# A change to a kernel

A Trainium2 kernel in Tile for eight cores. Each change is traced through the code before it is run; then its result is given, and at the end why.

## The inputs

From the reference program:

~~~python
D_MODEL = 1024
BATCH = 1
SEQ = 256
DEPTH = 2
N_MIXERS = 2
N_CONV_LAYERS = (DEPTH + 1) // 2
N_ATTN_LAYERS = DEPTH // 2
N_HEADS = 16
HEAD_DIM = D_MODEL // N_HEADS
MOBA_BLOCK = 256
MOBA_TOP_K = 3
Q_CHUNK = 64
CONV_WIDTH = 31
D_FF = 4 * D_MODEL
N_MOD = 6
EPS = 1e-6
kernel_name = "hybrid_conv_moba_adaln_trunk"
_drawn_inputs = setup_float32
def setup_float32(seed: int = 0) -> dict:
    key = jax.random.key(0)
    ks = iter(jax.random.split(key, 32))
    nrm = lambda shape, s: jax.random.normal(next(ks), shape, jnp.float32) * s
    D = D_MODEL
    return {
        "x": nrm((BATCH, SEQ, D), 1.0),
        "c": nrm((BATCH, D), 1.0),
        "ada_w": nrm((DEPTH, D, N_MOD * D), 0.5 * D ** -0.5),
        "ada_b": nrm((DEPTH, N_MOD * D), 0.02),
        "mix_norm_g": 1.0 + nrm((DEPTH, D), 0.1),
        "mlp_norm_g": 1.0 + nrm((DEPTH, D), 0.1),
        "conv_w_in": nrm((N_CONV_LAYERS, D, 2 * D), D ** -0.5),
        "conv_b_in": nrm((N_CONV_LAYERS, 2 * D), 0.02),
        "conv_dw": nrm((N_CONV_LAYERS, CONV_WIDTH, D), CONV_WIDTH ** -0.5),
        "conv_dw_b": nrm((N_CONV_LAYERS, D), 0.02),
        "conv_ln_g": 1.0 + nrm((N_CONV_LAYERS, D), 0.1),
        "conv_ln_b": nrm((N_CONV_LAYERS, D), 0.02),
        "conv_w_out": nrm((N_CONV_LAYERS, D, D), D ** -0.5),
        "conv_b_out": nrm((N_CONV_LAYERS, D), 0.02),
        "attn_w_qkv": nrm((N_ATTN_LAYERS, D, 3 * D), D ** -0.5),
        "attn_q_norm_g": 1.0 + nrm((N_ATTN_LAYERS, HEAD_DIM), 0.1),
        "attn_k_norm_g": 1.0 + nrm((N_ATTN_LAYERS, HEAD_DIM), 0.1),
        "attn_w_o": nrm((N_ATTN_LAYERS, D, D), D ** -0.5),
        "mlp_w1": nrm((DEPTH, D, D_FF), D ** -0.5),
        "mlp_w2": nrm((DEPTH, D_FF, D), D_FF ** -0.5),
    }
def setup_float32(seed=0):
    import zlib
    import numpy as np
    out = dict(_drawn_inputs(seed))
    spreads = {}
    factors = {'conv_b_in': 8.0,
     'conv_dw_b': 7.632,
     'conv_ln_b': 8.0,
     'conv_b_out': 8.0,
     'attn_q_norm_g': 8.0,
     'attn_k_norm_g': 6.435}
    for name, (base, spread) in spreads.items():
        noise = np.random.default_rng([zlib.crc32(name.encode()), seed]).standard_normal(out[name].shape)
        drawn = base * np.exp(spread * noise) if base else spread * noise
        out[name] = __import__('jax').numpy.asarray(drawn.astype(out[name].dtype))
    for name, factor in factors.items():
        out[name] = (out[name] * factor).astype(out[name].dtype)
    return out
def setup_inputs():
    return {k: jnp.asarray(v).astype(jnp.bfloat16) for k, v in setup_float32(0).items()}
~~~

## The kernel

This version passes the check below. Lines that stand in the diff are not repeated here, as marked.

~~~python
import numpy as np
import ml_dtypes
import concourse.bass as bass
from concourse import mybir
from concourse.masks import make_identity
BF = mybir.dt.bfloat16
F32 = mybir.dt.float32
ALL = ("core_a", "core_b", "hbm")
A = mybir.ActivationFunctionType
OP = mybir.AluOpType
AX = mybir.AxisListType
ET = mybir.EngineType
G8 = [list(range(8))]
EPS = 1e-6
def input_shard_spec():
    return {
        "c": (None, ALL),
        "ada_w": (None, ALL, None),
        "conv_dw": (None, None, ALL),
        "conv_dw_b": (None, ALL),
        "mlp_w1": (None, None, ALL),
        "mlp_w2": (None, ALL, None),
    }
def _alibi_rows():
    slopes = (2.0 ** (-8.0 * np.arange(1, 17) / 16)).astype(np.float32)
    full = slopes[:, None] * np.arange(256, dtype=np.float32)[None, :]
    parts, rest = [], full.copy()
    for _ in range(3):
        h = rest.astype(ml_dtypes.bfloat16)
        parts.append(h)
        rest = rest - h.astype(np.float32)
    rows = np.stack(parts, 0)
    return np.concatenate([rows[:, :, 0:128], rows], axis=2).reshape(3, 16 * 384)
def kernel(tc, ins, outs):
    nc = tc.nc
    P = 128
    with tc.sbuf_pool(name="sb", bufs=1) as sb, tc.psum_pool(name="psp", bufs=1) as psp:
        with tc.manual_schedule(engines={ET.SP, ET.PE, ET.DVE, ET.Activation, ET.Pool}):
            _emit(tc, nc, ins, outs, sb, psp, P)
def _emit(tc, nc, ins, outs, sb, psp, P):
    V, S, T, G = nc.vector, nc.scalar, nc.tensor, nc.gpsimd
    def tile(shape, dt, name, tag=None):
        return sb.tile(shape, dt, name=name, tag=tag or name)
    cnt = [0]
    def psum(shape, dt, tag):
        cnt[0] += 1
        return psp.tile(shape, dt, tag=tag, name=f"{tag}_{cnt[0]}")
    def exchange(pieces):
        with tc.collective(replica_groups=G8, shared_outs=[d for d, _, _, _ in pieces], sems=len(pieces)) as cc:
            incs = []
            for i, (d, s_, p, kind) in enumerate(pieces):
                incs.append(cc.remote_dma_broadcast_einops(d, s_, remote_sem=cc.sems[i], **{kind: p}))
            for i, (d, _, _, _) in enumerate(pieces):
                cc.wait_inc(cc.sems[i], incs[i], acquire=[d])
    def gate(loads, ev):
        for ld in loads:
# ... lines 57 to 87 stand in the diff
    G.dma_start(out=vb[8:16, :], in_=kp("conv_ln_b"))
    G.dma_start(out=vb[16:24, :], in_=kp("conv_b_out"))
    G.dma_start(out=vb[24:40, :], in_=kp("mlp_norm_g"))
    for i, nme in enumerate(("attn_q_norm_g", "attn_k_norm_g")):
        G.dma_start(out=vb[40 + i:41 + i, :].rearrange("o (h d) -> o h d", h=2), in_=ins[nme][:].unsqueeze(1).to_broadcast([1, 2, 64]))
    cmask = tile([P, P], BF, "cmask")
    G.memset(cmask[:], 0.0)
    G.affine_select(out=cmask[:], in_=cmask[:], compare_op=OP.is_ge, fill=-1e30, base=0,
                    pattern=[[-1, P]], channel_multiplier=1)
    plus8 = tile([P, 96], F32, "plus8")
    V.memset(plus8[:], 0.0)
    for c0 in (8, 32, 56, 80):
        V.memset(plus8[:, c0:c0 + 8], 0.125)
    ones = tile([P, 256], BF, "ones")
    V.memset(ones[:], 1.0)
    onesm = tile([P, P], BF, "onesm")
    V.memset(onesm[:], 1.0 / 1024)
    bones = tile([P, P], BF, "bones")
    V.memset(bones[:], 0.0)
    V.memset(bones[0:64, 0:64], 1.0 / 64)
    V.memset(bones[64:128, 64:128], 1.0 / 64)
    epst = tile([P, 1], F32, "epst")
    V.memset(epst[:], EPS)
    upad = tile([P, 286], BF, "upad")
    V.memset(upad[:, 0:30], 0.0)
    ones3 = tile([3, P], BF, "ones3")
    V.memset(ones3[:], 1.0)
    identf = tile([P, P], F32, "identf")
    V.tensor_copy(out=identf[:], in_=ident[:])
    pw = psum([P, 512], F32, "pW")
    def warm(n):
        for _ in range(n):
            T.matmul(pw[:, 0:256], lhsT=ident[:], rhs=ones[:], start=True, stop=True)
# ... lines 121 to 126 stand in the diff
    table(LNEXP)
    pva = psum([P, 1024], BF, "pA")
    T.transpose(pva[:, 0:112], va[:], ident[0:112, 0:112])
    vac = tile([P, 112], F32, "vac")
    V.tensor_copy(out=vac[:], in_=pva[:, 0:112])
    ab8 = tile([P, 96], F32, "ab8")
    V.scalar_tensor_tensor(out=ab8[:], in0=vac[:, 0:96], scalar=0.125, in1=plus8[:], op0=OP.mult, op1=OP.add)
    mixg = lambda l: vac[:, 96 + l * 8:104 + l * 8]
    pvd = psum([P, 1024], BF, "pB")
    T.transpose(pvd[:, 0:32], vd[:], ident[0:32, 0:32])
    dwc = tile([P, 32], BF, "dwc")
# ... lines 138 to 169 stand in the diff
    kb = tile([3, 768], BF, "kb")
    alibi_d = nc.inline_tensor(_alibi_rows(), name="alibi_rows")
    nc.sync.dma_start(out=kb[:], in_=alibi_d[:, bass.ds(pid * 768, 768)])
# ... lines 173 to 180 stand in the diff
            T.transpose(ptx[k // 4][:, k % 4, t * P:(t + 1) * P], xt[:, t, k * P:(k + 1) * P], ident[:])
    sq = tile([P, 3, 1024], BF, "sqx")
    ssx = tile([P, 3], F32, "ssx")
    rsx = tile([P, 2], F32, "rsx")
    S.activation(out=sq[:, 0, :], in_=xt[:, 0, :], func=A.Square, accum_out=ssx[:, 0:1])
    V.scalar_tensor_tensor(out=sq[:, 1, 0:512], in0=xt[:, 1, 512:1024], scalar=1.0, in1=xt[:, 1, 512:1024], op0=OP.mult, op1=OP.mult, accum_out=ssx[:, 2:3])
    S.activation(out=sq[:, 2, 0:512], in_=xt[:, 1, 0:512], func=A.Square, accum_out=ssx[:, 1:2])
    mods_sum("a")
    amul0 = tile([P, 8], F32, "amul0")
    V.tensor_tensor(out=amul0[:], in0=mod(0, 1), in1=mixg(0), op=OP.mult)
    shb0 = tile([P, 8], BF, "shb0")
    V.tensor_copy(out=shb0[:], in_=mod(0, 0))
    h0 = tile([P, 8, 256], BF, "h0")
    def evac0(k, eng):
        pt = ptx[k // 4][:, k % 4, :]
        if eng is V:
            V.tensor_scalar(out=h0[:, k, :], in0=pt, scalar1=amul0[:, k:k + 1], scalar2=None, op0=OP.mult)
        else:
            S.activation(out=h0[:, k, :], in_=pt, func=A.Copy, scale=amul0[:, k:k + 1])
# ... lines 200 to 210 stand in the diff
    for h in (1, 0):
        if h == 0:
            pg = psum([P, 512], F32, "pF")
            for k in range(8):
                T.matmul(pg[:, 0:256], lhsT=wci[:, k, 1, :], rhs=h0[:, k, :], start=k == 0, stop=k == 7)
            prs = psum([P, 512], F32, "pC")
            for t in range(2):
                T.matmul(prs[:, t * P:(t + 1) * P], lhsT=rsx[:, t:t + 1].to_broadcast([P, P]), rhs=identf[:], start=True, stop=True)
        for k in range(8):
            T.matmul(pcs[:, h:h + 1], lhsT=wci[:, k, h, :], rhs=shb0[:, k:k + 1], start=k == 0, stop=k == 7)
    bi = tile([P, 2], F32, "bi")
    V.tensor_copy(out=bi[:], in_=pvi[:, 0:2])
    cin = tile([P, 2], F32, "cin")
    V.tensor_tensor(out=cin[:, 1:2], in0=pcs[:, 1:2], in1=bi[:, 1:2], op=OP.add)
    rsb0 = tile([P, 256], F32, "rsb0")
    S.copy(out=rsb0[:], in_=prs[:, 0:256])
    pa = psum([P, 512], F32, "pG")
    for k in range(8):
        T.matmul(pa[:, 0:256], lhsT=wci[:, k, 0, :], rhs=h0[:, k, :], start=k == 0, stop=k == 7)
    gs = tile([P, 256], F32, "gs")
    V.tensor_tensor(out=gs[:], in0=pg[:, 0:256], in1=rsb0[:], op=OP.mult)
    sg = tile([P, 256], F32, "sg")
# ... lines 233 to 253 stand in the diff
    V.tensor_copy(out=vbc[:], in_=pvb[:, 0:42])
    lng, lnb, bout = vbc[:, 0:8], vbc[:, 8:16], vbc[:, 16:24]
    mlpg = lambda l: vbc[:, 24 + l * 8:32 + l * 8]
    pxo = psum([P, 8, 32], BF, "pB")
    for k in range(8):
        T.transpose(pxo[:, k, :], xo[:, k * P:(k + 1) * P], ident[0:32, 0:32])
    xres = tile([P, 8, 32], F32, "xres")
# ... lines 261 to 280 stand in the diff
    V.tensor_tensor(out=var[:], in0=psq[:, 0:32], in1=msq[:], op=OP.subtract)
    V.tensor_scalar(out=var[:], in0=var[:], scalar1=0.0, scalar2=None, op0=OP.max)
# ... lines 283 to 290 stand in the diff
    V.tensor_tensor(out=z[:], in0=z[:], in1=cb(lnb), op=OP.add)
    vv = tile([P, 8, 32], BF, "vv")
    S.activation(out=vv[:], in_=z[:], func=A.Silu)
    table(LNEXP)
    def proj_norm(w, rhs, xb, g1, amul, nm, exch):
        g1A = tile([P, 8], F32, "g1A" + nm)
        V.tensor_tensor(out=g1A[:], in0=g1, in1=amul, op=OP.mult)
        xbA = tile([P, 8, 32], F32, "xbA" + nm)
        V.tensor_tensor(out=xbA[:], in0=xb[:], in1=cb(amul), op=OP.mult)
        py = [psum([P, 4, 32], F32, t) for t in ("pG", "pF")]
        xr = tile([P, 8, 32], F32, "x" + nm)
        xa = tile([P, 8, 32], BF, "xa" + nm)
        tmp = tile([P, 8, 32], F32, "tm" + nm)
        for i in range(2):
            for m in range(4 * i, 4 * i + 4):
                for k in range(8):
                    T.matmul(py[i][:, m % 4, :], lhsT=w[:, k, m * P:(m + 1) * P], rhs=rhs[:, k, :], start=k == 0, stop=k == 7)
        for i in range(2):
            s = slice(4 * i, 4 * i + 4)
            V.tensor_tensor(out=tmp[:, s, :], in0=py[i][:], in1=cb(g1A[:, s], 4), op=OP.mult)
            ev = V.tensor_tensor(out=xa[:, s, :], in0=tmp[:, s, :], in1=xbA[:, s, :], op=OP.add)
        for i in range(2):
# ... lines 313 to 319 stand in the diff
        for i in range(2):
            S.activation(out=s2[:, 4 * i:4 * i + 4, :], in_=xr[:, 4 * i:4 * i + 4, :], func=A.Square)
        ps = psum([P, 512], F32, "pE")
# ... lines 323 to 335 stand in the diff
        pr_ = psum([P, 512], F32, tag)
        for m in range(n):
            for k in range(8):
                T.matmul(pr_[:, m:m + 1], lhsT=w(k, m), rhs=shb[:, k:k + 1], start=k == 0, stop=k == 7)
        col = tile([P, n], F32, "col" + nm)
        V.tensor_copy(out=col[:], in_=pr_[:, 0:n])
        return col
    PIECES = ((0, 4), (4, 6), (6, 8))
    def mlp(l, hg, rsb, col, nm, before_out, during):
        hid = tile([P, 4, 256], BF, "hid" + nm)
        pms = [psum([P, 2, 256], F32, t) for t in ("pA", "pB")]
        for kh in range(2):
            for m in range(4):
# ... lines 349 to 360 stand in the diff
        po = [psum([P, 2, 256], F32, t) for t in ("pC", "pD", "pE", "pF")]
        slot = lambda m: po[m % 4][:, m // 4, :]
        def evac(m):
            i = [i for i, (a, b) in enumerate(PIECES) if a <= m < b][0]
            src = slot(m).rearrange("p (s t) -> p s t", s=8)
            dst = hp[i][:, :, m - PIECES[i][0], :]
            if m == 7:
                V.tensor_scalar(out=dst[:, 0:4, :], in0=src[:, 0:4, :], scalar1=g2[:, m:m + 1], scalar2=None, op0=OP.mult)
                return S.activation(out=dst[:, 4:8, :], in_=src[:, 4:8, :], func=A.Copy, scale=g2[:, m:m + 1])
            if m % 2 == 0:
                return S.activation(out=dst, in_=src, func=A.Copy, scale=g2[:, m:m + 1])
            return V.tensor_scalar(out=dst, in0=src, scalar1=g2[:, m:m + 1], scalar2=None, op0=OP.mult)
        for k in range(4):
            for m in range(4):
                T.matmul(slot(m), lhsT=w2[l][:, k, m * P:(m + 1) * P], rhs=hid[:, k, :], start=k == 0, stop=k == 3)
        for m in range(4):
            evac(m)
        for m in range(4, 8):
            for k in range(4):
# ... lines 380 to 391 stand in the diff
    V.tensor_tensor(out=amul1[:], in0=mod(0, 4), in1=mlpg(0), op=OP.mult)
    gb = tile([P, 8], F32, "gb")
    V.tensor_tensor(out=gb[:], in0=mod(0, 2), in1=bout, op=OP.mult)
    xb = tile([P, 8, 32], F32, "xb")
    V.tensor_tensor(out=xb[:], in0=xres[:], in1=cb(gb[:]), op=OP.add)
    cols = {}
    def during1():
        cols[1] = shift_cols(mod(0, 3), lambda k, m: w1[0][:, k, m * P:(m + 1) * P], 4, "1", "pC")
        warm(6)
    x1, hg1, rsb1, ev = proj_norm(wout, vv, xb, mod(0, 2), amul1[:], "1", during1)
    wqkv = tile([P, 8, 3, P], BF, "wqkv")
    def load_qkv(h):
        return nc.sync.dma_start(out=wqkv[:, :, h, :], in_=ins["attn_w_qkv"][0, :, bass.ds(pid * 128 + h * 1024, 128)].rearrange("(k p) n -> p k n", p=P))
# ... lines 405 to 510 stand in the diff
    def during4():
        cols[3] = shift_cols(mod(1, 3), lambda k, m: w1[1][:, k, m * P:(m + 1) * P], 4, "3", "pC")
        warm(6)
# ... lines 514 to 530 stand in the diff
~~~

## The check

Each version is built for the chip and then run in the instruction-level simulator with its race detector on. The run must end, and the outputs must be finite and agree with the reference within bounds. A version can fail by a data race, a semaphore race, a deadlock, NaN or inf, wrong values, a read of memory that it has not written, or a refusal by the build. The simulator fills memory that was never written with NaN and refuses most reads of bytes that still belong to an earlier tile. Tile gives a tile its slot at its first write; tiles of one tag take their slots in the order in which the code first writes them, while other ready work may be reordered; a deadlock over slots is found when the kernel is built. The race detector takes semaphore waits and drains, with what follows from them, as order. Queue order serves between TensorE's matmuls and transposes, except in the row-tile case below; on another engine it does not order a compute instruction's write after an earlier compute instruction's read, whatever the distance. It also counts as data races, when nothing orders them, two engines on one PSUM bank and 32-partition quadrant, reads included; two matmuls from different row tiles of one tiling mode into one bank and quadrant; and two Pool instructions in which different Q7 cores both read or both write the same 16 partitions, the cores being counted from each operand's start partition. A wait on an engine's compute instruction covers its earlier compute instructions. Most reads of SBUF or PSUM bytes last written under another tensor's name are refused, padding included.

## Change 1, to the kernel above

~~~diff
--- before.py
+++ after.py
@@ -57,31 +57,31 @@
             tc.add_manual_dep(ld.ins, ev.ins.name, mybir.DependencyInfo(mybir.DependencyClass.Sync, mybir.DependencyReason.DATA), reason="pace loads")
     table = S.preload_act_table_set
     SILU, LNEXP, SIGM = "silu_and_others", "natural_log_exp_and_others", "sigmoid_and_others"
-    ct = tile([P, 1], BF, "ct")
-    nc.sync.dma_start(out=ct[:], in_=ins["c"][0].rearrange("(p o) -> p o", o=1))
     adaw = tile([P, 2, 6144], BF, "adaw")
     def load_ada(l, j0, j1):
         return nc.sync.dma_start(out=adaw[:, l, j0 * P:j1 * P], in_=ins["ada_w"][l, :, j0 * P:j1 * P])
     load_ada(0, 0, 16)
+    ct = tile([P, 1], BF, "ct")
+    S.dma_start(out=ct[:], in_=ins["c"][0].rearrange("(p o) -> p o", o=1))
     va = tile([112, P], BF, "va")
-    S.dma_start(out=va[0:96, :], in_=ins["ada_b"][:].rearrange("l (k p) -> (l k) p", p=P))
-    S.dma_start(out=va[96:112, :], in_=ins["mix_norm_g"][:].rearrange("l (k p) -> (l k) p", p=P))
+    nc.sync.dma_start(out=va[0:96, :], in_=ins["ada_b"][:].rearrange("l (k p) -> (l k) p", p=P))
     vd = tile([32, P], BF, "vd")
     S.dma_start(out=vd[0:31, :], in_=ins["conv_dw"][0])
+    S.dma_start(out=vd[31:32, :], in_=ins["conv_dw_b"][:])
+    S.dma_start(out=va[96:112, :], in_=ins["mix_norm_g"][:].rearrange("l (k p) -> (l k) p", p=P))
     xt = tile([P, 2, 1024], BF, "xt")
     for t in range(2):
         nc.sync.dma_start(out=xt[:, t, :], in_=ins["x"][0, t * P:(t + 1) * P, :])
     pid = nc.sync.partition_id()
-    vi = tile([2, P], BF, "vi")
-    nc.sync.dma_start(out=vi[:], in_=ins["conv_b_in"][0].rearrange("(h c) -> h c", h=2)[:, bass.ds(pid * 128, 128)])
     wci = tile([P, 8, 2, P], BF, "wci")
     def load_ci(q, h):
         src = ins["conv_w_in"][0].rearrange("(k p) (h n) -> p k h n", p=P, h=2)
         return nc.sync.dma_start(out=wci[:, 4 * q:4 * q + 4, h, :], in_=src[:, 4 * q:4 * q + 4, h, bass.ds(pid * 128, 128)])
     load_ci(0, 1)
+    vi = tile([2, P], BF, "vi")
+    nc.sync.dma_start(out=vi[:], in_=ins["conv_b_in"][0].rearrange("(h c) -> h c", h=2)[:, bass.ds(pid * 128, 128)])
     ident = tile([P, P], BF, "ident")
     make_identity(nc, ident[:])
-    G.dma_start(out=vd[31:32, :], in_=ins["conv_dw_b"][:])
     vb = tile([48, P], BF, "vb")
     kp = lambda nme: ins[nme][:].rearrange("l (k p) -> (l k) p", p=P)
     G.dma_start(out=vb[0:8, :], in_=kp("conv_ln_g"))
@@ -121,6 +121,7 @@
     def rsqrt(out, in_):
         S.activation(out=out, in_=in_, func=A.Ln, bias=epst[0:in_.shape[0], :])
         return S.activation(out=out, in_=out, func=A.Exp, scale=-0.5)
+    warm(12)
     table(SILU)
     cond = tile([P, 1], BF, "cond")
     S.activation(out=cond[:], in_=ct[:], func=A.Silu)
@@ -138,32 +139,34 @@
     V.tensor_copy(out=dwc[:], in_=pvd[:, 0:32])
     dwb = tile([P, 1], F32, "dwb")
     V.tensor_copy(out=dwb[:], in_=pvd[:, 31:32])
-    dg = tile([P, 31, P], BF, "dg")
+    dg = tile([P, 20, P], BF, "dg")
+    dg2 = tile([P, 11, P], BF, "dg2")
     def diag(j0, j1):
         V.tensor_tensor(out=dg[:, j0:j1, :], in0=ident[:].unsqueeze(1).to_broadcast([P, j1 - j0, P]),
                         in1=dwc[:, j0:j1].unsqueeze(2).to_broadcast([P, j1 - j0, P]), op=OP.mult)
     mods = tile([P, 96], F32, "mods")
     mod = lambda l, j: mods[:, l * 48 + j * 8:l * 48 + j * 8 + 8]
     mparts = {}
-    def gemv(name, l, j0, j1, tag):
-        n = j1 - j0
+    def gemv(name, cols, tag):
+        c0, c1 = cols
+        n = c1 - c0
         pm = psum([P, 512], F32, tag)
-        for j in range(n):
-            T.matmul(pm[:, j:j + 1], lhsT=adaw[:, l, (j0 + j) * P:(j0 + j + 1) * P], rhs=cond[:], start=True, stop=True)
-        c0 = l * 48 + j0
+        for i, c in enumerate(range(c0, c1)):
+            l, j = c // 48, c % 48
+            T.matmul(pm[:, i:i + 1], lhsT=adaw[:, l, j * P:(j + 1) * P], rhs=cond[:], start=True, stop=True)
         part = tile([P, n], F32, "mp" + name)
-        ev = V.tensor_tensor(out=part[:], in0=pm[:, 0:n], in1=ab8[:, c0:c0 + n], op=OP.add)
+        ev = V.tensor_tensor(out=part[:], in0=pm[:, 0:n], in1=ab8[:, c0:c1], op=OP.add)
         allp = tile([P, 8, n], F32, "ma" + name)
-        mparts[name] = (part, allp, c0, n)
-        exchange([(allp[:], part[:], "R p f -> S p R f", "repeat")])
-        return ev
+        mparts[name] = (allp, c0, n)
+        return (allp[:], part[:], "R p f -> S p R f", "repeat"), ev
     def mods_sum(name):
-        _, allp, c0, n = mparts[name]
+        allp, c0, n = mparts[name]
         V.tensor_reduce(out=mods[:, c0:c0 + n], in_=allp[:].rearrange("p r f -> p f r"), axis=AX.X, op=OP.add)
-    diag(0, 4)
-    ev = gemv("a", 0, 0, 16, "pC")
-    loads = [load_ci(1, 1), load_ci(0, 0), load_ci(1, 0)]
-    gate(loads[:1], ev)
+    diag(0, 2)
+    piece, ev = gemv("a", (0, 16), "pC")
+    exchange([piece])
+    lds = [load_ci(1, 1), load_ci(0, 0), load_ci(1, 0)]
+    gate(lds[:1], ev)
     load_ada(0, 16, 40)
     xo = tile([32, 1024], BF, "xo")
     nc.sync.dma_start(out=xo[:], in_=ins["x"][0, bass.ds(pid * 32, 32), :])
@@ -173,8 +176,10 @@
     wout = tile([P, 8, 1024], BF, "wout", "wo")
     def load_k(dst, src, q, n):
         return nc.sync.dma_start(out=dst[:, q * n:(q + 1) * n, :], in_=src.rearrange("(k p) n -> p k n", p=P)[:, q * n:(q + 1) * n, :])
-    for q in range(2):
-        load_k(wout, ins["conv_w_out"][0], q, 2)
+    for q in range(5):
+        load_k(wout, ins["conv_w_out"][0], q, 1)
+    G.tensor_tensor(out=dg2[:], in0=ident[:].unsqueeze(1).to_broadcast([P, 11, P]),
+                    in1=dwc[:, 20:31].unsqueeze(2).to_broadcast([P, 11, P]), op=OP.mult)
     ptx = [psum([P, 4, 256], BF, "pD"), psum([P, 4, 256], BF, "pE")]
     for t in range(2):
         for k in range(8):
@@ -200,11 +205,14 @@
     evac0(0, V)
     V.tensor_tensor(out=ssx[:, 1:2], in0=ssx[:, 1:2], in1=ssx[:, 2:3], op=OP.add)
     rl_ = tile([P, 2], F32, "rlx")
+    evac0(1, S)
+    evac0(3, S)
     S.activation(out=rl_[:], in_=ssx[:, 0:2], func=A.Ln, bias=epst[:], scale=1.0 / 1024)
     S.activation(out=rsx[:], in_=rl_[:], func=A.Exp, scale=-0.5)
     table(SIGM)
-    for k, e in ((1, V), (2, V), (3, V), (4, V), (5, S), (6, V), (7, S)):
-        evac0(k, e)
+    for k in (2, 4, 5, 6, 7):
+        evac0(k, V)
+    diag(2, 11)
     pvi = psum([P, 1024], BF, "pA")
     T.transpose(pvi[:, 0:2], vi[:], ident[0:2, 0:2])
     pcs = psum([P, 512], F32, "pB")
@@ -233,21 +241,27 @@
     S.activation(out=sg[:], in_=gs[:], func=A.Sigmoid, bias=cin[:, 1:2])
     table(LNEXP)
     V.tensor_tensor(out=cin[:, 0:1], in0=pcs[:, 0:1], in1=bi[:, 0:1], op=OP.add)
-    diag(4, 16)
     as_ = tile([P, 256], F32, "as_")
     V.tensor_tensor(out=as_[:], in0=pa[:, 0:256], in1=rsb0[:], op=OP.mult)
     V.scalar_tensor_tensor(out=upad[:, 30:286], in0=as_[:], scalar=cin[:, 0:1], in1=sg[:], op0=OP.add, op1=OP.mult)
-    diag(16, 31)
-    pc = psum([P, 512], F32, "pD")
-    for j in range(31):
-        T.matmul(pc[:, 0:256], lhsT=dg[:, j, :], rhs=upad[:, j:j + 256], start=j == 0, stop=j == 30)
+    diag(11, 20)
     u2 = tile([P, 256], BF, "u2")
     ut = tile([P, 8, 32], BF, "ut")
-    V.tensor_scalar(out=u2[:, 0:128], in0=pc[:, 0:128], scalar1=dwb[:], scalar2=None, op0=OP.add)
-    ev = S.activation(out=u2[:, 128:256], in_=pc[:, 128:256], func=A.Identity, bias=dwb[:])
-    exchange([(ut[:], u2[:].rearrange("p (s t) -> p s t", s=8), "R p S t -> S p R t", "rearrange")])
-    loads = [load_k(wout, ins["conv_w_out"][0], q, 2) for q in range(2, 4)]
-    gate(loads[:1], ev)
+    for hf in range(2):
+        t0 = 128 * hf
+        pc = psum([P, 512], F32, ("pD", "pE")[hf])
+        for j in range(31):
+            w = dg[:, j, :] if j < 20 else dg2[:, j - 20, :]
+            T.matmul(pc[:, 0:128], lhsT=w, rhs=upad[:, t0 + j:t0 + j + 128], start=j == 0, stop=j == 30)
+        if hf == 0:
+            V.tensor_scalar(out=u2[:, 0:128], in0=pc[:, 0:128], scalar1=dwb[:], scalar2=None, op0=OP.add)
+        else:
+            evu = S.activation(out=u2[:, 128:256], in_=pc[:, 0:128], func=A.Identity, bias=dwb[:])
+    piece, ev = gemv("b", (16, 40), "pC")
+    exchange([(ut[:], u2[:].rearrange("p (s t) -> p s t", s=8), "R p S t -> S p R t", "rearrange"), piece])
+    gate([load_k(wout, ins["conv_w_out"][0], 5, 1)], evu)
+    lds = [load_k(wout, ins["conv_w_out"][0], q, 1) for q in (6, 7)]
+    gate(lds[:1], ev)
     pvb = psum([P, 1024], BF, "pA")
     T.transpose(pvb[:, 0:42], vb[0:42, :], ident[0:42, 0:42])
     vbc = tile([P, 42], F32, "vbc")
@@ -261,20 +275,21 @@
     V.tensor_copy(out=xres[:], in_=pxo[:])
     qkg = tile([P, 1], F32, "qkg")
     V.scalar_tensor_tensor(out=qkg[:], in0=vbc[:, 40:41], scalar=0.125, in1=vbc[:, 41:42], op0=OP.mult, op1=OP.mult)
-    gemv("b", 0, 16, 40, "pC")
-    w1 = [tile([P, 8, 512], BF, f"w1_{l}", "w1") for l in range(2)]
-    w2 = [tile([P, 4, 1024], BF, f"w2_{l}", "w2") for l in range(2)]
+    w1 = [tile([P, 8, 512], BF, "w1_0", "w1")]
+    w2 = [tile([P, 4, 1024], BF, "w2_0", "w2")]
     [load_k(w1[0], ins["mlp_w1"][0], q, 4) for q in range(2)]
     bc = lambda ap, n=8: ap.unsqueeze(1).to_broadcast([P, n, 32])
     cb = lambda ap, n=8: ap.unsqueeze(2).to_broadcast([P, n, 32])
     usq = tile([P, 8, 32], BF, "usq")
     V.tensor_tensor(out=usq[:], in0=ut[:], in1=ut[:], op=OP.mult)
-    pmean = psum([P, 512], F32, "pE")
+    d = tile([P, 8, 32], F32, "d")
+    pmean = psum([P, 512], F32, "pG")
     for k in range(8):
         T.matmul(pmean[:, 0:32], lhsT=onesm[:], rhs=ut[:, k, :], start=k == 0, stop=k == 7)
     psq = psum([P, 512], F32, "pF")
     for k in range(8):
         T.matmul(psq[:, 0:32], lhsT=onesm[:], rhs=usq[:, k, :], start=k == 0, stop=k == 7)
+    V.tensor_tensor(out=d[:], in0=ut[:], in1=bc(pmean[:, 0:32]), op=OP.subtract)
     msq = tile([P, 32], F32, "msq")
     S.activation(out=msq[:], in_=pmean[:, 0:32], func=A.Square)
     var = tile([P, 32], F32, "var")
@@ -283,8 +298,6 @@
     rln = tile([P, 32], F32, "rln")
     rsqrt(rln[:], var[:])
     table(SILU)
-    d = tile([P, 8, 32], F32, "d")
-    V.tensor_tensor(out=d[:], in0=ut[:], in1=bc(pmean[:, 0:32]), op=OP.subtract)
     V.tensor_tensor(out=d[:], in0=d[:], in1=cb(lng), op=OP.mult)
     z = tile([P, 8, 32], F32, "z")
     V.tensor_tensor(out=z[:], in0=d[:], in1=bc(rln[:]), op=OP.mult)
@@ -313,7 +326,7 @@
             s = slice(4 * i, 4 * i + 4)
             V.tensor_tensor(out=xr[:, s, :], in0=py[i][:], in1=cb(g1[:, s], 4), op=OP.mult)
             V.tensor_tensor(out=xr[:, s, :], in0=xr[:, s, :], in1=xb[:, s, :], op=OP.add)
-        hg, rsb = stats_send(xr, xa, nm, exch)
+        hg, rsb, ev = stats_send(xr, xa, nm, exch)
         return xr, hg, rsb, ev
     def stats_send(xr, xa, nm, during):
         s2 = tile([P, 8, 32], BF, "s2" + nm)
@@ -323,13 +336,13 @@
         for k in range(8):
             T.matmul(ps[:, 0:32], lhsT=onesm[:], rhs=s2[:, k, :], start=k == 0, stop=k == 7)
         rr = tile([P, 32], F32, "rr" + nm)
-        rsqrt(rr[:], ps[:, 0:32])
+        ev = rsqrt(rr[:], ps[:, 0:32])
         hg = [tile([P, 4, 256], BF, f"hg{nm}{i}") for i in range(2)]
         rsb = tile([P, 256], F32, "rsb" + nm)
         exchange([(hg[i][:].rearrange("p k (r t) -> p k r t", r=8), xa[:, 4 * i:4 * i + 4, :], "R p k t -> S p k R t", "repeat") for i in range(2)]
                  + [(rsb[:].rearrange("p (r t) -> p r t", r=8), rr[:], "R p t -> S p R t", "repeat")])
         during()
-        return hg, rsb
+        return hg, rsb, ev
     def shift_cols(sh, w, n, nm, tag):
         shb = tile([P, 8], BF, "shb" + nm)
         V.tensor_copy(out=shb[:], in_=sh)
@@ -349,12 +362,19 @@
                 for k in range(4):
                     T.matmul(pms[m // 2][:, m % 2, :], lhsT=w1[l][:, kh * 4 + k, m * P:(m + 1) * P], rhs=hg[kh][:, k, :],
                              start=kh == 0 and k == 0 and m % 2 == 0, stop=kh == 1 and k == 3 and m % 2 == 1)
+        tt = [tile([P, 256], F32, f"tt{nm}{m}") for m in range(4)]
+        rl = [tile([P, 256], BF, f"rl{nm}{m}") for m in range(4)]
+        def sqr(m):
+            V.tensor_tensor(out=hid[:, m, :], in0=rl[m][:], in1=rl[m][:], op=OP.mult)
         for m in range(4):
-            tt = tile([P, 256], F32, f"tt{nm}{m}")
-            V.tensor_tensor(out=tt[:], in0=pms[m // 2][:, m % 2, :], in1=rsb[:], op=OP.mult)
-            rl = tile([P, 256], BF, f"rl{nm}{m}")
-            S.activation(out=rl[:], in_=tt[:], func=A.Relu, bias=col[:, m:m + 1])
-            V.tensor_tensor(out=hid[:, m, :], in0=rl[:], in1=rl[:], op=OP.mult)
+            V.tensor_tensor(out=tt[m][:], in0=pms[m // 2][:, m % 2, :], in1=rsb[:], op=OP.mult)
+            if m < 3:
+                S.activation(out=rl[m][:], in_=tt[m][:], func=A.Relu, bias=col[:, m:m + 1])
+            else:
+                V.tensor_scalar(out=rl[m][:], in0=tt[m][:], scalar1=col[:, m:m + 1], scalar2=0.0, op0=OP.add, op1=OP.max)
+            if m > 0:
+                sqr(m - 1)
+        sqr(3)
         before_out()
         g2 = mod(l, 5)
         hp = [tile([P, 8, b - a, 32], BF, f"hp{nm}{i}") for i, (a, b) in enumerate(PIECES)]
@@ -380,12 +400,12 @@
                 T.matmul(slot(m), lhsT=w2[l][:, k, m * P:(m + 1) * P], rhs=hid[:, k, :], start=k == 0, stop=k == 3)
             ev = evac(m)
         rp = [tile([P, 8, 32 * (b - a)], BF, f"rp{nm}{i}") for i, (a, b) in enumerate(PIECES)]
-        exchange([(rp[i][:], hp[i][:].rearrange("p s m t -> p s (m t)"), "R p S f -> S p R f", "rearrange") for i in range(3)])
-        during()
-        pr = psum([P, 8, 32], F32, "pG")
+        extra = during()
+        exchange([(rp[i][:], hp[i][:].rearrange("p s m t -> p s (m t)"), "R p S f -> S p R f", "rearrange") for i in range(3)] + extra)
+        pr = [psum([P, 4, 32], F32, t) for t in ("pG", "pA")]
         for i, (a, b) in enumerate(PIECES):
             for r in range(8):
-                T.matmul(pr[:, a:b, :].rearrange("p m t -> p (m t)"), lhsT=ident[:], rhs=rp[i][:, r, :], start=r == 0, stop=r == 7)
+                T.matmul(pr[a // 4][:, a % 4:a % 4 + b - a, :].rearrange("p m t -> p (m t)"), lhsT=ident[:], rhs=rp[i][:, r, :], start=r == 0, stop=r == 7)
         return pr, ev
     mods_sum("b")
     amul1 = tile([P, 8], F32, "amul1")
@@ -405,106 +425,122 @@
     lds = [load_k(w2[0], ins["mlp_w2"][0], 0, 2), load_ada(0, 40, 48), load_k(w2[0], ins["mlp_w2"][0], 1, 2), load_ada(1, 0, 16), load_qkv(0)]
     gate(lds[:1], ev)
     def before1():
-        gemv("e", 0, 40, 48, "pG")
+        piece, _ = gemv("e", (40, 48), "pG")
+        exchange([piece])
         mods_sum("e")
     def during2():
-        gemv("c", 1, 0, 16, "pA")
-        warm(4)
+        piece, _ = gemv("c", (48, 64), "pB")
+        warm(3)
+        return [piece]
     pr, ev = mlp(0, hg1, rsb1, cols[1], "1", before1, during2)
+    mods_sum("c")
+    amul2 = tile([P, 8], F32, "amul2")
+    V.tensor_tensor(out=amul2[:], in0=mod(1, 1), in1=mixg(1), op=OP.mult)
     x2 = tile([P, 8, 32], F32, "x2")
     xa2 = tile([P, 8, 32], BF, "xa2")
-    V.tensor_tensor(out=xa2[:], in0=pr[:], in1=x1[:], op=OP.add)
-    ev2 = V.tensor_tensor(out=x2[:], in0=pr[:], in1=x1[:], op=OP.add)
+    for i in range(2):
+        s_ = slice(4 * i, 4 * i + 4)
+        V.tensor_tensor(out=x2[:, s_, :], in0=pr[i][:], in1=x1[:, s_, :], op=OP.add)
+        V.tensor_tensor(out=xa2[:, s_, :], in0=x2[:, s_, :], in1=cb(amul2[:, s_], 4), op=OP.mult)
     lds = [load_qkv(1), load_qkv(2)]
     gate(lds[:1], ev)
-    wqs = tile([P, 8, 3, P], BF, "wqs")
     psc = []
     def during3():
-        mods_sum("c")
-        amul2 = tile([P, 8], F32, "amul2")
-        V.tensor_tensor(out=amul2[:], in0=mod(1, 1), in1=mixg(1), op=OP.mult)
-        for h in range(3):
-            if h == 2:
-                cols["q"] = shift_cols(mod(1, 0), lambda k, m: wqkv[:, k, m, :], 3, "2", "pD")
-            for k in range(8):
-                V.tensor_scalar(out=wqs[:, k, h, :], in0=wqkv[:, k, h, :], scalar1=amul2[:, k:k + 1], scalar2=None, op0=OP.mult)
         psc.extend([psum([P, 512], F32, "pF"), psum([P, 512], F32, "pG")])
         for i in range(2):
-            T.matmul(psc[i][:, 0:384], lhsT=ones3[:], rhs=kb[:, i * 384:(i + 1) * 384], start=True, stop=False)
-            for c0, nk in ((0, 128), (128, 256)):
-                T.matmul(psc[i][:, c0 + nk - 128:c0 + nk], lhsT=ident[:], rhs=cmask[:], start=False, stop=False)
-    hg2, rsb2 = stats_send(x2, xa2, "2", during3)
+            T.matmul(psc[i][:, 0:256], lhsT=ones3[:], rhs=kb[:, i * 384 + 128:(i + 1) * 384], start=True, stop=False)
+            T.matmul(psc[i][:, 128:256], lhsT=ident[:], rhs=cmask[:], start=False, stop=False)
+        warm(6)
+        cols["q"] = shift_cols(mod(1, 0), lambda k, m: wqkv[:, k, m, :], 3, "2", "pD")
+    hg2, rsb2, ev2 = stats_send(x2, xa2, "2", during3)
     wo = tile([P, 8, 1024], BF, "wo", "wo")
-    lds = [load_ada(1, 16, 48)] + [load_k(wo, ins["attn_w_o"][0], q, 2) for q in range(4)]
+    lds = [load_ada(1, 16, 48)] + [load_k(wo, ins["attn_w_o"][0], q, 2) for q in range(2)]
     gate(lds[:1], ev2)
     colq = cols["q"]
-    cqg = tile([P, 1], F32, "cqg")
     pqk = [psum([P, 512], F32, t) for t in ("pA", "pB", "pC")]
-    for h in range(3):
-        for kh in range(2):
-            for k in range(4):
-                T.matmul(pqk[h][:, 0:256], lhsT=wqs[:, kh * 4 + k, h, :], rhs=hg2[kh][:, k, :], start=kh == 0 and k == 0, stop=kh == 1 and k == 3)
+    def qkv_mm(h, kh):
+        for k in range(4):
+            T.matmul(pqk[h][:, 0:256], lhsT=wqkv[:, kh * 4 + k, h, :], rhs=hg2[kh][:, k, :], start=kh == 0 and k == 0, stop=kh == 1 and k == 3)
     tq = [tile([P, 256], F32, f"tq{h}") for h in range(3)]
+    sqk = [tile([P, 256], BF, f"sqk{h}") for h in range(2)]
     qk = [tile([P, 256], BF, f"qk{h}") for h in range(2)]
     rqk = [tile([P, 256], F32, f"rqk{h}") for h in range(2)]
     tqg = tile([P, 256], F32, "tqg")
+    pss = [psum([P, 512], F32, t) for t in ("pD", "pE")]
     for h in range(2):
+        for kh in range(2):
+            qkv_mm(h, kh)
         V.tensor_tensor(out=tq[h][:], in0=pqk[h][:, 0:256], in1=rsb2[:], op=OP.mult)
-        sqk = tile([P, 256], BF, f"sqk{h}")
-        S.activation(out=sqk[:], in_=tq[h][:], func=A.Square, bias=colq[:, h:h + 1])
-        pss = psum([P, 512], F32, ("pD", "pE")[h])
-        T.matmul(pss[:, 0:256], lhsT=bones[:], rhs=sqk[:], start=True, stop=True)
-        rsqrt(rqk[h][:], pss[:, 0:256])
+        S.activation(out=sqk[h][:], in_=tq[h][:], func=A.Square, bias=colq[:, h:h + 1])
+    qkv_mm(2, 0)
+    T.matmul(pss[0][:, 0:256], lhsT=bones[:], rhs=sqk[0][:], start=True, stop=True)
+    T.matmul(pss[1][:, 0:256], lhsT=bones[:], rhs=sqk[1][:], start=True, stop=True)
+    qkv_mm(2, 1)
+    piece, evd = gemv("d", (64, 96), "pW")
+    exchange([piece])
+    lds = [load_k(wo, ins["attn_w_o"][0], q, 2) for q in range(2, 4)]
+    gate(lds[:1], evd)
+    for h in range(2):
+        rsqrt(rqk[h][:], pss[h][:, 0:256])
     V.tensor_scalar(out=tqg[:], in0=tq[0][:], scalar1=colq[:, 0:1], scalar2=qkg[:], op0=OP.add, op1=OP.mult)
+    V.tensor_tensor(out=qk[0][:], in0=tqg[:], in1=rqk[0][:], op=OP.mult)
     V.tensor_tensor(out=tq[2][:], in0=pqk[2][:, 0:256], in1=rsb2[:], op=OP.mult)
-    V.tensor_tensor(out=qk[0][:], in0=tqg[:], in1=rqk[0][:], op=OP.mult)
     V.scalar_tensor_tensor(out=qk[1][:], in0=tq[1][:], scalar=colq[:, 1:2], in1=rqk[1][:], op0=OP.add, op1=OP.mult)
     vch = tile([P, 256], BF, "vch")
     S.activation(out=vch[:], in_=tq[2][:], func=A.Identity, bias=colq[:, 2:3])
-    for i in range(2):
-        b = slice(64 * i, 64 * i + 64)
-        for c0, nk in ((128, 256), (0, 128)):
-            T.matmul(psc[i][:, c0:c0 + nk], lhsT=qk[0][b, c0:c0 + 128], rhs=qk[1][b, 0:nk], start=False, stop=c0 == 0)
-    pvt = psum([P, 1024], BF, "pA")
+    pss0 = psum([P, 2, P], F32, "pA")
+    for i in range(2):
+        T.matmul(pss0[:, i, :], lhsT=ones3[:], rhs=kb[:, i * 384:i * 384 + 128], start=i == 0, stop=False)
+        T.matmul(pss0[:, i, :], lhsT=ident[:], rhs=cmask[:], start=False, stop=False)
+    hd = lambda i: slice(64 * i, 64 * i + 64)
+    for i in range(2):
+        T.matmul(psc[i][:, 0:256], lhsT=qk[0][hd(i), 128:256], rhs=qk[1][hd(i), :], start=False, stop=True)
+    for i in range(2):
+        T.matmul(pss0[:, i, :], lhsT=qk[0][hd(i), 0:128], rhs=qk[1][hd(i), 0:128], start=False, stop=i == 1)
+    pvt = psum([P, 1024], BF, "pC")
     for t in range(2):
         T.transpose(pvt[:, t * P:(t + 1) * P], vch[:, t * P:(t + 1) * P], ident[:])
     vt = tile([P, 256], BF, "vt")
-    nmx = tile([P, 4], F32, "nmx")
-    sm = tile([P, 4], F32, "sm")
-    rsm = tile([P, 4], F32, "rsm")
-    pb = tile([P, 2, 384], BF, "pb")
-    pbn = tile([P, 2, 384], BF, "pbn")
-    ptt = tile([P, 2, 384], BF, "ptt")
-    work = [(0, 128, 384), (1, 128, 384), (0, 0, 128), (1, 0, 128)]
-    for j, (i, c0, c1) in enumerate(work):
-        V.tensor_reduce(out=nmx[:, j:j + 1], in_=psc[i][:, c0:c1], axis=AX.X, op=OP.max, negate=True)
-        S.activation(out=pb[:, i, c0:c1], in_=psc[i][:, c0:c1], func=A.Exp, bias=nmx[:, j:j + 1], accum_out=sm[:, j:j + 1])
+    nmx = [tile([P, 2], F32, f"nmx{i}") for i in range(2)]
+    sm = [tile([P, 1], F32, f"sm{j}") for j in range(4)]
+    rsm = [tile([P, 1], F32, f"rsm{j}") for j in range(4)]
+    work = [(0, 256), (1, 256), (0, 128), (1, 128)]
+    pb = [tile([P, n], BF, f"pb{j}") for j, (_, n) in enumerate(work)]
+    pbn = [tile([P, n], BF, f"pbn{j}") for j, (_, n) in enumerate(work)]
+    ptt = [tile([P, n], BF, f"ptt{j}") for j, (_, n) in enumerate(work)]
+    scores = [psc[0][:, 0:256], psc[1][:, 0:256], pss0[:, 0, :], pss0[:, 1, :]]
+    for i in range(2):
+        V.tensor_reduce(out=nmx[0][:, i:i + 1], in_=scores[i], axis=AX.X, op=OP.max, negate=True)
+    V.tensor_reduce(out=nmx[1][:], in_=pss0[:], axis=AX.X, op=OP.max, negate=True)
+    for j in range(4):
+        S.activation(out=pb[j][:], in_=scores[j], func=A.Exp, bias=nmx[j // 2][:, j % 2:j % 2 + 1], accum_out=sm[j][:])
     S.copy(out=vt[:], in_=pvt[:, 0:256])
-    pt = [psum([P, 1024], BF, t) for t in ("pD", "pE")]
-    for j, (i, c0, c1) in enumerate(work):
-        V.reciprocal(out=rsm[:, j:j + 1], in_=sm[:, j:j + 1])
-        V.tensor_scalar(out=pbn[:, i, c0:c1], in0=pb[:, i, c0:c1], scalar1=rsm[:, j:j + 1], scalar2=None, op0=OP.mult)
-        for b0 in range(c0, c1, P):
-            T.transpose(pt[i][:, b0:b0 + P], pbn[:, i, b0:b0 + P], ident[:])
-    po = psum([P, 512], F32, "pB")
-    for j, (i, c0, c1) in enumerate(work):
-        (S.copy if i == 0 else V.tensor_copy)(out=ptt[:, i, c0:c1], in_=pt[i][:, c0:c1])
-    for j, (i, c0, c1) in enumerate(work):
-        b = slice(64 * i, 64 * i + 64)
-        vs = lambda t: vt[:, t * 128 + 64 * i:t * 128 + 64 * i + 64]
-        if c0 == 128:
-            T.matmul(po[b, 128:256], lhsT=vs(0), rhs=ptt[:, i, 128:256], start=True, stop=False)
-            T.matmul(po[b, 128:256], lhsT=vs(1), rhs=ptt[:, i, 256:384], start=False, stop=True)
-        else:
-            T.matmul(po[b, 0:128], lhsT=vs(0), rhs=ptt[:, i, 0:128], start=True, stop=True)
+    pt = [psum([P, 1024], BF, t) for t in ("pD", "pE", "pF", "pG")]
+    for j, (i, n) in enumerate(work):
+        V.reciprocal(out=rsm[j][:], in_=sm[j][:])
+        V.tensor_scalar(out=pbn[j][:], in0=pb[j][:], scalar1=rsm[j][:], scalar2=None, op0=OP.mult)
+        for b0 in range(0, n, P):
+            T.transpose(pt[j][:, b0:b0 + P], pbn[j][:, b0:b0 + P], ident[:])
+    S.copy(out=ptt[0][:], in_=pt[0][:, 0:256])
+    S.copy(out=ptt[1][:], in_=pt[1][:, 0:256])
+    V.tensor_copy(out=ptt[2][:], in_=pt[2][:, 0:128])
+    V.tensor_copy(out=ptt[3][:], in_=pt[3][:, 0:128])
+    vs = lambda t, i: vt[:, t * 128 + 64 * i:t * 128 + 64 * i + 64]
+    po = [psum([P, 512], F32, t) for t in ("pB", "pA")]
+    for i in range(2):
+        T.matmul(po[0][hd(i), 0:128], lhsT=vs(0, i), rhs=ptt[i][:, 0:128], start=True, stop=False)
+        T.matmul(po[0][hd(i), 0:128], lhsT=vs(1, i), rhs=ptt[i][:, 128:256], start=False, stop=True)
+    for i in range(2):
+        T.matmul(po[1][hd(i), 0:128], lhsT=vs(0, i), rhs=ptt[2 + i][:], start=True, stop=True)
     ob = tile([P, 256], BF, "ob")
-    V.tensor_copy(out=ob[:, 128:256], in_=po[:, 128:256])
-    ev = S.copy(out=ob[:, 0:128], in_=po[:, 0:128])
+    S.copy(out=ob[:, 128:256], in_=po[0][:, 0:128])
+    ev = V.tensor_copy(out=ob[:, 0:128], in_=po[1][:, 0:128])
     ot = tile([P, 8, 32], BF, "ot")
     exchange([(ot[:], ob[:].rearrange("p (s t) -> p s t", s=8), "R p S t -> S p R t", "rearrange")])
+    w1.append(tile([P, 8, 512], BF, "w1_1", "w1"))
+    w2.append(tile([P, 4, 1024], BF, "w2_1", "w2"))
     lds = [load_k(w1[1], ins["mlp_w1"][1], q, 4) for q in range(2)]
     gate(lds[:1], ev)
-    gemv("d", 1, 16, 48, "pA")
     mods_sum("d")
     amul3 = tile([P, 8], F32, "amul3")
     V.tensor_tensor(out=amul3[:], in0=mod(1, 4), in1=mlpg(1), op=OP.mult)
@@ -514,17 +550,22 @@
     x3, hg3, rsb3, ev = proj_norm(wo, ot, x2, mod(1, 2), amul3[:], "3", during4)
     lds = [load_k(w2[1], ins["mlp_w2"][1], q, 2) for q in range(2)]
     gate(lds[:1], ev)
-    pr, ev = mlp(1, hg3, rsb3, cols[3], "3", lambda: None, lambda: warm(4))
+    def during5():
+        warm(3)
+        return []
+    pr, ev = mlp(1, hg3, rsb3, cols[3], "3", lambda: None, during5)
     x4 = tile([P, 8, 32], BF, "x4")
-    V.tensor_tensor(out=x4[:], in0=pr[:], in1=x3[:], op=OP.add)
-    pf = psum([P, 2, P], BF, "pA")
-    for k in range(8):
-        g, j = k // 2, k % 2
-        T.transpose(pf[32 * g:32 * g + 32, j, :], x4[:, k, :], ident[:], tile_position=(0, 32 * g))
-    fo = tile([P, 256], BF, "fo")
-    V.tensor_copy(out=fo[:], in_=pf[:].rearrange("p j c -> p (j c)"))
-    fin = tile([P, 8, 256], BF, "fin")
-    exchange([(fin[:], fo[:], "R p f -> S p R f", "repeat")])
+    fo = tile([P, 2, P], BF, "fo")
+    fin = [tile([P, 8, 256], BF, f"fin{i}") for i in range(2)]
     ov = outs[0][0].rearrange("(r t) (g f) -> g t r f", t=32, g=4)
+    for i in range(2):
+        s_ = slice(4 * i, 4 * i + 4)
+        V.tensor_tensor(out=x4[:, s_, :], in0=pr[i][:], in1=x3[:, s_, :], op=OP.add)
+        pf = psum([P, 2, P], BF, ("pB", "pC")[i])
+        for k in range(4 * i, 4 * i + 4):
+            g, j = k // 2, k % 2
+            T.transpose(pf[32 * g:32 * g + 32, j, :], x4[:, k, :], ident[:], tile_position=(0, 32 * g))
+        V.tensor_copy(out=fo[64 * i:64 * i + 64], in_=pf[64 * i:64 * i + 64])
+    exchange([(fin[i][64 * i:64 * i + 64], fo[64 * i:64 * i + 64].rearrange("p j c -> p (j c)"), "R p f -> S p R f", "repeat") for i in range(2)])
     for g in range(4):
-        (nc.sync if g % 2 == 0 else nc.scalar).dma_start(out=ov[g], in_=fin[32 * g:32 * g + 32])
+        (nc.sync if g % 2 == 0 else nc.scalar).dma_start(out=ov[g], in_=fin[g // 2][32 * g:32 * g + 32])
~~~

### Trace

1. The diff, hunk by hunk.
   - Prologue: `ct`, `va`, `vd[31:32]` and `vi` change DMA queue or place.
   - `warm(12)` is added before `table(SILU)`, on bank tag pW.
   - `dg` shrinks to 20 slots, and `dg2` (11 slots) is filled on Pool.
   - `gemv` takes global columns and returns a piece; exchanges are merged.
   - `wout` loads in eighths, and the evacuations are reordered.
   - The convolution is split into two halves on pD and pE.
   - gemv "b" shares the `ut` exchange; `pmean` moves to pG and `d` moves earlier.
   - `stats_send` returns `ev`.
   - `mlp`: lists `tt`/`rl`, Relu 3 on Vector, and `pr` split over pG and pA.
   - Attention: `wqs` is gone, `xa2` carries `amul2`, early scores share `pss0` on pA, and gemv "d" moves to tag pW.
   - The tail is split into halves `fin[0]`, `fin[1]`.

2. Prologue. `va[0:96]` is written from SP and `va[96:112]` from ACT, both before `T.transpose(pva[:, 0:112], va[:], ...)`. `vd` rows 0:31 and 31 both arrive on ACT before `pvd`. Every row has a writer under its own name. `warm(12)` reads `ident` and `ones`, both written above it.

3. `dg2` on Pool: `ident`, `dwc` and `dg2` are all SBUF and start at partition 0, so core k works on partitions 16k to 16k+15 for each operand. No PSUM operand is present. Taps: j=0 reads `dg[:,0]`, j=19 `dg[:,19]`, j=20 `dg2[:,0]`, j=30 `dg2[:,10]`. `diag(0,2)`, `diag(2,11)` and `diag(11,20)` fill 0 to 19 exactly. Closed.

4. Convolution halves. hf=0 reads `upad` columns j to j+127; hf=1 reads 128+j to 255+j, at most 285 of 286. pD and pE were `ptx`, whose last readers are the `evac0` calls above. Vector reads pD while TensorE writes pE, so the banks differ.

5. Merged exchange pieces. gemv "a" covers columns 0:16, "b" 16:40, "e" 40:48, "c" 48:64, "d" 64:96: together 96. `mods_sum("c")` comes after the `mlp` exchange that carries "c", and `mods_sum("d")` after its own exchange. `mod(1,0)` and `mod(1,1)` are columns 48 to 63, inside "c".

6. The `mlp` reduction: PIECES (0,4) goes to `pr[0][:,0:4]`, (4,6) to `pr[1][:,0:2]`, (6,8) to `pr[1][:,2:4]`. The second pair's `start` comes after the first pair's `stop`, on disjoint columns, so cleared bits cost nothing. `x2` and `xa2` read all eight k. The scale `amul2` moved from weights to activations gives the same product, while `x2` keeps the unscaled residual for `rsqrt`.

7. Tag pW. Does another tile take the bank that `warm` keeps using? `pw = psum([P, 512], F32, "pW")` is made once, in a pool with `bufs=1`, and `warm` closes over that tile. Every `warm(n)` writes `pw[:, 0:256]`. The change adds `piece, evd = gemv("d", (64, 96), "pW")`, where `pm = psum([P, 512], F32, tag)` is a second tile of that tag. Its first write is `T.matmul(pm[:, 0:1], ...)` for column 64.
   - Before it, `pw` is written by `warm(12)`, by `during1`, by `during2` with `warm(3)` and by `during3` with `warm(6)`.
   - After it, `pw` is still written: `during4` runs `warm(6)`, then `during5` runs `warm(3)`. No line reassigns `pw`.

8. What that means for the slot. One slot serves pW. `pm` gets it only once `pw` is released, and the release depends on all accessors of `pw`, the nine late matmuls included. Those are TensorE instructions that stand after gemv "d" in the code. `tc.manual_schedule(engines={ET.SP, ET.PE, ...})` names PE, and read as its name says it keeps TensorE in written order. Then column 64's matmul waits for the release, the release waits for `warm(3)` in `during5`, and that matmul stands behind column 64's in the same queue: a cycle. Could the warm matmuls overtake? They need only `ident`, `ones` and `pw`, so a free scheduler could issue them first and break the cycle. Only the manual order rules that out, and its body is not printed.

9. The scores in `pss0`. `pss0 = psum([P, 2, P], F32, "pA")` is 1 KiB per partition, one bank. The last loop issues `T.matmul(pss0[:, i, :], lhsT=qk[0][hd(i), 0:128], ...)` for i=0 with operands on partitions 0 to 63 and for i=1 on partitions 64 to 127. The contraction is 64 rows, so these are row tiles 0 and 64 of one tiling mode. Both write all four quadrants of pA, back to back. The Trainium skill's PSUM page says different row tiles may not access one bank at the same time and that software must order them. Queue order does not serve there, and no wait stands between the two. In the old code `psc[0]` and `psc[1]` sat in different banks. This is a data race if the kernel gets as far as the simulator.

10. Remaining attention. `psc[i]` opens 256 columns with `start=True`, then adds mask and scores. `po[0]` and `po[1]` write partitions 0:64 and 64:128 from K=128 operands: column tiles on different quadrants. `pt` takes pD to pG after `pss` and `psc` were read. `ptt[2]` and `ptt[3]` each hold 128 columns, and all are written.

11. Tail. `fin[0]` is sent and read on partitions 0:64, `fin[1]` on 64:128; `g // 2` selects the matching half. `pf` for i=0 fills partitions 0:64 and for i=1 64:128, and the copies read only those.

12. Weighing. Two faults stand. The pW slot cycle would be met at the build, before any simulation, and depends on TensorE keeping its written order under `manual_schedule`. The `pss0` row-tile race follows on any schedule that builds. The forecast is therefore a slot deadlock at the build, with a data race on pA as the alternative; a pass is very unlikely.

Verdict before the run: it deadlocks (chance of passing: 4 in 100).

### Result

The version deadlocked.

~~~text
concourse.bass_interp.DeadlockException: Deadlock detected!
Tile pW_42_969 (needed by I-970, InstMatmult from kernel.py::156) is waiting for a slot of tag 'pW' of pool 'psp' (bufs=1); all of that tag's slots are held by pW_1_160.
If the tiles on a line above must be live at the same time, raise bufs= for their tag or give some of them another tag.
Core 0, ins I-971, InstMatmult from kernel.py::156 deadlocked waiting for instruction I-970, InstMatmult from kernel.py::156 to start in instruction I-971
Core 0, ins I-972, InstMatmult from kernel.py::156 deadlocked waiting for instruction I-971, InstMatmult from kernel.py::156 to start in instruction I-972
Core 0, ins I-974, InstMatmult from kernel.py::156 deadlocked waiting for instruction I-972, InstMatmult from kernels/tile_own_3
~~~

## Trying a fix

Steps 7 and 8 found it: `pW_42_969` is gemv "d"'s `pm`, `I-970` its first matmul, `pW_1_160` is `pw`. The message is cut after `I-974`. The repair gives `pm` tag pB, free after `tq[1]`, and mends step 9's `pss0` race with one bank per head.

~~~diff
--- before.py
+++ after.py
@@ -477,5 +477,5 @@
     T.matmul(pss[1][:, 0:256], lhsT=bones[:], rhs=sqk[1][:], start=True, stop=True)
     qkv_mm(2, 1)
-    piece, evd = gemv("d", (64, 96), "pW")
+    piece, evd = gemv("d", (64, 96), "pB")
     exchange([piece])
     lds = [load_k(wo, ins["attn_w_o"][0], q, 2) for q in range(2, 4)]
@@ -489,13 +489,13 @@
     vch = tile([P, 256], BF, "vch")
     S.activation(out=vch[:], in_=tq[2][:], func=A.Identity, bias=colq[:, 2:3])
-    pss0 = psum([P, 2, P], F32, "pA")
-    for i in range(2):
-        T.matmul(pss0[:, i, :], lhsT=ones3[:], rhs=kb[:, i * 384:i * 384 + 128], start=i == 0, stop=False)
-        T.matmul(pss0[:, i, :], lhsT=ident[:], rhs=cmask[:], start=False, stop=False)
+    pss0 = [psum([P, 512], F32, t) for t in ("pA", "pB")]
+    for i in range(2):
+        T.matmul(pss0[i][:, 0:128], lhsT=ones3[:], rhs=kb[:, i * 384:i * 384 + 128], start=True, stop=False)
+        T.matmul(pss0[i][:, 0:128], lhsT=ident[:], rhs=cmask[:], start=False, stop=False)
     hd = lambda i: slice(64 * i, 64 * i + 64)
     for i in range(2):
         T.matmul(psc[i][:, 0:256], lhsT=qk[0][hd(i), 128:256], rhs=qk[1][hd(i), :], start=False, stop=True)
     for i in range(2):
-        T.matmul(pss0[:, i, :], lhsT=qk[0][hd(i), 0:128], rhs=qk[1][hd(i), 0:128], start=False, stop=i == 1)
+        T.matmul(pss0[i][:, 0:128], lhsT=qk[0][hd(i), 0:128], rhs=qk[1][hd(i), 0:128], start=False, stop=True)
     pvt = psum([P, 1024], BF, "pC")
     for t in range(2):
@@ -509,8 +509,7 @@
     pbn = [tile([P, n], BF, f"pbn{j}") for j, (_, n) in enumerate(work)]
     ptt = [tile([P, n], BF, f"ptt{j}") for j, (_, n) in enumerate(work)]
-    scores = [psc[0][:, 0:256], psc[1][:, 0:256], pss0[:, 0, :], pss0[:, 1, :]]
-    for i in range(2):
-        V.tensor_reduce(out=nmx[0][:, i:i + 1], in_=scores[i], axis=AX.X, op=OP.max, negate=True)
-    V.tensor_reduce(out=nmx[1][:], in_=pss0[:], axis=AX.X, op=OP.max, negate=True)
+    scores = [psc[0][:, 0:256], psc[1][:, 0:256], pss0[0][:, 0:128], pss0[1][:, 0:128]]
+    for j in range(4):
+        V.tensor_reduce(out=nmx[j // 2][:, j % 2:j % 2 + 1], in_=scores[j], axis=AX.X, op=OP.max, negate=True)
     for j in range(4):
         S.activation(out=pb[j][:], in_=scores[j], func=A.Exp, bias=nmx[j // 2][:, j % 2:j % 2 + 1], accum_out=sm[j][:])
~~~

Tag pB now passes from `pqk[1]` to `pm`, `pss0[1]` and `po[0]`, each after the former's last reader, so no slot cycle remains; pA passes from `pqk[0]` to `pss0[0]` and `po[1]`. Each score bank has one 64-row tile, opened by its own `start=True`. No further bank is needed. The remaining risk is a fault the build stop hid, in the merged exchanges or the split tail, which weighs less than the closed two. Chance of passing: 82 in 100.

The patched version passed the check.

The pass confirms that the slot cycle is gone, and the patch cures it at its source; the patched version was not run on a chip. Splitting `pss0` was tested only together with it, so the race of step 9 was never reported and that hunk is not proven alone. The patch gives up the shared `pss0` bank and its single `tensor_reduce`, and head 1's early scores now follow gemv "d"'s add. No printed line shows another place to mend.

## Why change 1 failed

The deciding rule, one slot per tag held until the last accessor of its tile, comes from Tile's rules and the message. In the kernel before the change gemv "d" used "pA", and no printed line gave pW to anything but `pw`, so the late `warm` calls kept a slot that nobody else wanted. The build stops while ordering, so no program exists for a chip to run.

The trace in hindsight. Steps 7 and 8 decided it, and both hold. Step 8 rested partly on a guess, that `manual_schedule` keeps TensorE in written order, its body being unprinted; the deadlock itself bears that out. Step 9's second fault, the two 64-row score matmuls at rows 0 and 64 in one bank, was not run, since the build stopped first. The patched version does not have it: `pss0 = [psum([P, 512], F32, t) for t in ("pA", "pB")]` gives each row tile its own bank. The Trainium skill's PSUM page leaves keeping row tiles apart to software.

To carry over. When a change gives a new SBUF or PSUM tile an existing tag that has one slot, as pW has here with `bufs=1`, find the last use of the tile that now holds that tag, including uses inside closures such as `warm`; if any must come after the new tile's first write, because it stands later on the same engine and that engine is kept in order, or because it depends on that write through other instructions, the build deadlocks.
